# A change to a kernel

A Trainium2 kernel in raw Bass. Each change is traced through the code before it is run; then its result is given, and at the end why.

## The inputs

From the reference program:

~~~python
D_MODEL = 1024
BATCH = 1
SEQ = 256
DEPTH = 2
N_MEM = 256
HEAD_DIM = 64
ROPE_THETA = 500000.0
ROPE_FRACTION = 4
RMS_EPS = 1e-6
NEG_INF = -1e30
TINY = 1e-20
DSA_HEADS = 8
DSA_IDX_HEADS = 8
DSA_IDX_DIM = 32
DSA_TOPK = 256
DSA_QBLOCK = 128
MOBA_HEADS = 8
MOBA_BLOCK = 256
MOBA_TOPK = 3
MOBA_QBLOCK = 32
NSA_HEADS = 16
NSA_GROUPS = 4
NSA_CMP_LEN = 32
NSA_CMP_STRIDE = 16
NSA_SEL_LEN = 64
NSA_SEL_TOPK = 16
NSA_WINDOW = 512
NSA_QBLOCK = 32
NSA_FORCE = 1e4
MEM_HEADS = 4
MEM_HEAD_DIM = 128
D_FF = ((8 * D_MODEL + 3 * 256 - 1) // (3 * 256)) * 256
AB_SIZES = (DSA_HEADS * HEAD_DIM, HEAD_DIM, HEAD_DIM, DSA_IDX_HEADS * DSA_IDX_DIM, DSA_IDX_DIM, DSA_IDX_HEADS, MOBA_HEADS * HEAD_DIM, MOBA_HEADS * HEAD_DIM, MOBA_HEADS * HEAD_DIM)
AB_WIDTH = sum(AB_SIZES)
AB_MIX_WIDTH = (DSA_HEADS + MOBA_HEADS) * HEAD_DIM
C_SIZES = (NSA_HEADS * HEAD_DIM,) + (NSA_GROUPS * HEAD_DIM,) * 6 + (NSA_HEADS * 3,)
C_WIDTH = sum(C_SIZES)
C_MIX_WIDTH = NSA_HEADS * HEAD_DIM
def setup_inputs(seed=0):
    out = dict(first_inputs(seed))
    for name, value in second_inputs(seed + 1).items():
        if name != "x":
            out[name + "_2"] = value
    return out
def setup_inputs(seed=0):
    import zlib
    import numpy as np
    out = dict(_drawn_inputs(seed))
    spreads = {}
    factors = {'norm_mem': 8.0,
     'norm_mem_src': 7.384,
     'dsa_q_norm': 8.0,
     'dsa_k_norm': 8.0,
     'moba_q_norm': 8.0,
     'moba_k_norm': 8.0,
     'nsa_q_norm': 8.0,
     'nsa_kcmp_norm': 8.0,
     'nsa_ksel_norm': 8.0,
     'nsa_kwin_norm': 8.0,
     'nsa_cmp_pos_k': 7.731,
     'mem_q_norm': 8.0,
     'mem_k_norm': 8.0,
     'gm_ln_b_2': 20.39,
     'mla_q_norm_g_2': 8.0,
     'mla_kv_norm_g_2': 4.918,
     'hg_norm_g_2': 23.431,
     'ffn_norm_g_2': 3.654,
     'gm_ln_g_2': 8.0,
     'gm_b_s_2': 2.682,
     'ff_conv_b_2': 8.0}
    for name, (base, spread) in spreads.items():
        noise = np.random.default_rng([zlib.crc32(name.encode()), seed]).standard_normal(out[name].shape)
        drawn = base * np.exp(spread * noise) if base else spread * noise
        out[name] = jnp.asarray(drawn.astype(out[name].dtype))
    for name, factor in factors.items():
        out[name] = (out[name] * factor).astype(out[name].dtype)
    return out
~~~

## The kernel

This version passes the check below. Parts that the changes do not touch are left out, as marked.

~~~python
from contextlib import ExitStack
import numpy as np
import concourse.bass as bass
from concourse import mybir
F32 = mybir.dt.float32
I32 = mybir.dt.int32
ALU = mybir.AluOpType
ACT = mybir.ActivationFunctionType
AX_X = mybir.AxisListType.X
P = 128
TOK = 256
TT = TOK // P
D = 1024
# ... lines 14 to 27 left out
GM_INNER, GM_GROUPS = 2048, 8
# ... lines 29 to 44 left out
def make_plan():
# ... lines 46 to 80 left out
        engines = [lin.freer] * n
# ... lines 82 to 123 left out
        for engine, place in zip(engines, places):
# ... lines 125 to 130 left out
    for g, place in enumerate(used):
# ... lines 132 to 151 left out
ADA_DOWN = (1, 1, 1, 1, 1, 2, 2, 2, 1)
ADA_GMO = (1, 1, 0, 1, 1, 0, 1, 1, 0)
ADA_UP = [(t < FT - 1) + (t in (4, 9, 14)) for t in range(FT)]
ADA_FFN = sum(ADA_UP) + sum(ADA_DOWN)
KBLOCK = 4
ADD_SLOTS = 6
PLAN, FREER, TILES, USED, BANK_WAITS = make_plan()
SLABS = -(-TILES // SLAB)
def tiles_of(lin):
    if lin.kind == "S":
        out = []
        for kind, ns in lin.units:
            if kind == "pair":
                out += [(2 * j + e, n) for n in ns for e in range(2) for j in range(lin.K // 2)]
            else:
                out += [(k, n) for n in ns for k in range(lin.K)]
        return out
    if lin.kind == "T":
        return [(k, n) for p in range(0, lin.N, 4) for k in range(lin.K) for n in range(p, min(p + 4, lin.N))]
    if lin.kind == "V":
        return ([(k, n) for k in range(lin.K) for n in range(4)]
                + [(2 * j + e, n + d) for p in range(4, lin.N, 4) for n in (p, p + 2) for e in range(2)
                   for j in range(lin.K // 2) for d in range(2)])
    return [(k, n) for n in range(lin.N) for k in range(lin.K)]
def offsets(parts):
    at, out = 0, {}
    for name, n in parts:
        out[name] = (at, n)
        at += n
    return out, at
COLS, NCOLS = offsets(
    [(f"{n}{i}", DK) for n in ("norm_mix", "norm_mem", "norm_mem_src", "norm_ffn") for i in range(2)]
    + [(f"{n}{i}", DK) for n in ("mix2_", "ffn2_") for i in range(LAYERS2)] + [("final", DK)]
    + [(f"ada_b{i}", ADA_T) for i in range(LAYERS2)] + [(f"conv_w{i}", 3 * 2 * FT) for i in range(LAYERS2)]
    + [(f"conv_b{i}", 2 * FT) for i in range(LAYERS2)] + [("lb", LAYERS2 * DK), ("hg_norm", 1)]
    + [("pos_k", CMP_LEN), ("pos_v", CMP_LEN)])
NORM_AB = (2 * AB_HEADS + AB_HEADS + 1) * HD
NORM_NSA = (NSA_HEADS + 2 * NSA_GROUPS) * HD
ROWS, NROWS = offsets([("ab", NORM_AB), ("nsa", NORM_NSA), ("kcmp", HD), ("memq0", MEM_DIM), ("memk0", MEM_DIM),
                       ("memq1", MEM_DIM), ("memk1", MEM_DIM), ("mla", MLA_QR + MLA_KVR)])
CONST, NCONST = offsets([("ones", P), ("ident", P), ("freq", 44), ("causal", TT * TOK), ("cmpmask", TT * 16),
# ... lines 193 to 198 stand in the diff
AB_PARTS = ((AB_K, 9), (AB_BQ, 8), (AB_BK, 8))
NS_PARTS = ((NS_Q, 8), (NS_Q + 512, 8), (NS_KS, 8))
HID, TM, QT = 0, 5632, 11008
QRT, KT, KWT, OT, PB, PT, MEMS = QT + 2048, QT + 4096, QT + 6144, QT + 7168, QT + 9216, QT + 10752, QT + 11776
ARENA = MEMS + 2 * DK * TOK
def build(nc, stream, adaw_d, crow_d, xin, memin, cols_d, rows_d, gmrows_d, gmws_d, cmpw_d, consts_d, pos_d, out_d):
    with ExitStack() as ctx:
        def sb(name, shape, dt=F32):
            return ctx.enter_context(nc.sbuf_tensor(name, shape, dt))
        ring = sb("ring", [P, RING * SLAB * P])
        x = sb("x", [P, DK, TOK])
        h = sb("h", [P, DK, TOK])
        cols = sb("cols", [P, NCOLS])
        cst = sb("cst", [P, NCONST])
        rowt = sb("rowt", [P, NORM_AB])
        arena = sb("arena", [P, ARENA])
        rstd = sb("rstd", [P, 2, TOK])
        mod = sb("mod", [P, LAYERS2, ADA_T])
        fin = sb("fin", [P, 2, 2 * DK])
        crow = sb("crow", [P, D])
        adat = sb("adat", [P, ADA_RING, D])
        rope = sb("rope", [P, 2, TT, 44])
        posi = sb("posi", [P, 2 * TT], I32)
        stat = sb("stat", [P, 7, 56])
        att_s = sb("att_s", [P, 3, 3, 2])
        pair01 = ctx.enter_context(nc.psum_tensor("pair01", [P, 2, 512], F32))
        singles = [ctx.enter_context(nc.psum_tensor(f"bank{i}", [P, 512], F32)) for i in (2, 3, 4)]
        pair56 = ctx.enter_context(nc.psum_tensor("pair56", [P, 2, 512], F32))
        bank7 = ctx.enter_context(nc.psum_tensor("bank7", [P, 512], F32))
        banks = [pair01[:, 0, :], pair01[:, 1, :], *singles, pair56[:, 0, :], pair56[:, 1, :], bank7]
        spair = (pair56, pair01)
        SUMB, SB, TB = 4, (5, 6), (7, 3)
        OB = (4, 2)
        LATE = (2, 3)
        GM_MB = (2, 4)
        sems = {}
        def sem(name):
            if name not in sems:
                sems[name] = ctx.enter_context(nc.semaphore(name))
            return sems[name]
        def view(at, *shape):
            n = int(np.prod(shape))
            v = arena[:, at:at + n]
            names = "abcde"[:len(shape)]
            if len(shape) > 1:
                v = v.rearrange(f"p ({' '.join(names)}) -> p {' '.join(names)}", **dict(zip(names[:-1], shape)))
            return v
# ... lines 246 to 257 left out
        qT, qrT, kT, kwT = view(QT, 8, TOK), view(QRT, 8, TOK), view(KT, 8, TOK), view(KWT, 4, TOK)
# ... lines 259 to 261 left out
        rtmp = view(QT, 4, TT, 44)
        memT, mT = view(MEMS, DK, TOK), view(MEMS + DK * TOK, DK, TOK)
        upW = view(TM + 1280, 2, 4, DK // 2, P)
        downW = [[view(TM + 1024 + m * FT // 2 * P, FT // 2, P) for m in range(3)] + [view(at, FT // 2, P)]
                 for at in (QT, MEMS)]
        upT = (view(QT, 4, DK // 2, P), view(MEMS, 4, DK // 2, P))
        downT = view(QT + 6144, 4, FT // 2, P)
        low, high = view(QT + 2048, 2, 8, P), view(MEMS + 2048, 2, 8, P)
        panelW = (view(QT + 6144, 4, DK, P), view(HID, 4, DK, P))
        wide = view(MEMS + 2048, 8, TOK)
        gm_uW, gm_outW = view(QT + 6144, 2, 4, DK // 2, P), [view(QT + 6144 + DK * P * m, DK, P) for m in range(4)]
        gm_outT = view(QT, 4, DK, P)
# ... lines 274 to 288 left out
        gm_lng, gm_lnb = view(QT, GM_INNER), view(QT + 2048, GM_INNER)
        gm_bs = view(QT + 4096, GM_GROUPS, P)
        gm_ws = view(QT + 5120, GM_GROUPS, P)
# ... lines 292 to 313 left out
        def dsa_unit(pair, qt):
            nk = P * (qt + 1)
            return dict(qt=qt, nk=nk, scale=HD ** -0.5, mask=selmask[:, qt, 0:nk], gate=None, dv=HD,
                        s=[[(qT[HD * e:HD * e + HD, pair, qt * P:qt * P + P], kT[HD * e:HD * e + HD, 0, 0:nk])]
# ... lines 318 to 320 left out
        def moba_unit(pair, qt):
            nk = P * (qt + 1)
            return dict(qt=qt, nk=nk, scale=HD ** -0.5, mask=causal[:, qt, 0:nk], gate=None, dv=HD,
                        s=[[(qT[HD * e:HD * e + HD, 4 + pair, qt * P:qt * P + P],
                             kT[HD * e:HD * e + HD, 1 + pair, 0:nk])] for e in range(2)],
# ... lines 326 to 328 left out
        def nsa_units(kind):
            def make(pair, qt):
                g = pair // 2
                gate = [stat[:, 5 + qt, 3 * (2 * pair + e) + kind:3 * (2 * pair + e) + kind + 1] for e in range(2)]
                if kind == 0:
                    return dict(qt=qt, nk=N_CMP, scale=HD ** -0.5, mask=cmpmask[:, qt, 0:N_CMP], gate=gate, dv=HD,
# ... lines 335 to 337 left out
                nk = P * (qt + 1)
                keys, v0 = (kT, NS_VS) if kind == 1 else (kwT, NS_VW)
                return dict(qt=qt, nk=nk, scale=HD ** -0.5, mask=causal[:, qt, 0:nk], gate=gate, dv=HD,
                            s=[[(qrT[HD * e:HD * e + HD, pair, qt * P:qt * P + P],
                                 keys[HD * e:HD * e + HD, g, 0:nk])] for e in range(2)],
# ... lines 343 to 345 left out
        def mem_unit(pair, qt):
            return dict(qt=qt, nk=TOK, scale=MEM_DIM ** -0.5, mask=None, gate=None, dv=MEM_DIM,
# ... lines 348 to 351 left out
        def mla_unit(pair, qt):
            nk = P * (qt + 1)
            s = []
            for e in range(2):
                hd = 2 * pair + e
                s.append([(qT[:, hd, qt * P:qt * P + P], kT[:, hd, 0:nk]),
                          (qrT[HD * e:HD * e + HD, pair, qt * P:qt * P + P], krT[HD * e:HD * e + HD, 0:nk])])
            return dict(qt=qt, nk=nk, scale=192 ** -0.5, mask=causal[:, qt, 0:nk], gate=None, dv=P, s=s,
# ... lines 360 to 362 left out
        def fused(un):
            return un["mask"] is not None and un["nk"] == TOK
# ... lines 365 to 452 left out
        ADDED_AT = {q: n for n, q in enumerate(q for q, pair in enumerate(UP_PAIRS) if pair[2][:3] == "cup")}
        def gm_out_own(name):
            lin = PLAN["gm_u" + name[6:]]
            last = (lin.pair0 + len(lin.pairs) - 1) % 2
            return [gm_outW[m] for m in (2 - 2 * last, 2 * last, 3 - 2 * last, 2 * last + 1)]
        def down_own(name):
            return gm_out_own(name) if name.startswith("gm_out") else downW[name != "down0"]
        FIRST = {}
        for g, place in enumerate(USED):
            if len(place) > 1:
                FIRST[g] = len(FIRST) + 1
        hg_first = [0] + [2 + 4 * lv for lv in range(9)]
        block = ctx.enter_context(nc.Block())
        @block.gpsimd
        def _(pool):
            def rows(n, name, at):
                o, w = ROWS[name]
                pool.dma_start(rowt[:, at:at + w], rows_d[:, o:o + w]).then_inc(sem("rows_in"), 16)
                return at + w
            def ada_tiles(first, last):
                for n in range(first, last):
                    if n >= ADA_RING:
                        pool.wait_ge(sem("ada_done"), n - ADA_RING + 1)
                    pool.dma_start(adat[:, n % ADA_RING, :], adaw_d[n]).then_inc(sem(f"ada_in{n % ADA_RING}"), 16)
            ada_sent, pairs_added = [0], [0]
            def ada(n):
                last = min(ada_sent[0] + n, LAYERS2 * ADA_T)
                ada_tiles(ada_sent[0], last)
                ada_sent[0] = last
            def weights_added(n):
                for q in list(ADDED_AT)[pairs_added[0]:pairs_added[0] + n]:
                    d, slot = UP_PAIRS[q][0] // SLAB + 1, ADDED_AT[q] % ADD_SLOTS
                    r = d % RING
                    pool.wait_ge(sem(f"slab_in{r}"), 16 * (d // RING + 1))
                    half = SLAB * P // 2
                    pool.dma_start(ring[:, r * SLAB * P:r * SLAB * P + half], stream[d][:, half:2 * half],
                                   accum_op=ALU.add).then_inc(sem(f"added{slot}"), 16)
                pairs_added[0] += n
            def conv_rows(i, rows_at=None):
                paired = [ns[0] for ns, _, _ in PLAN[f"cup{i}"].pairs]
                weights_added(sum(t < 5 for t in paired))
# ... lines 494 to 507 stand in the diff
            pool.wait_ge(sem("rows_in"), 16)
            pool.wait_ge(sem("rows_used0"), 1)
            rows(2, "memk0", rows(1, "memq0", 0))
            pool.wait_ge(sem("rows_in"), 48)
            ada(sum(ADA_OUT))
            pool.wait_ge(sem("rows_used1"), 1)
            rows(4, "kcmp", rows(3, "nsa", 0))
            pool.wait_ge(sem("rows_in"), 80)
            ada(ADA_RING + ADA_FFN)
            pool.wait_ge(sem("hid_free"), 1)
            pool.dma_start(view(HID, 2 * CMP_LEN * HD + 2 * HD), cmpw_d).then_inc(sem("cmpw_in"), 16)
            pool.wait_ge(sem("cmpw_in"), 16)
            ada(sum(ADA_NSA.values()))
            pool.wait_ge(sem("rows_used2"), 1)
            rows(6, "memk1", rows(5, "memq1", 0))
            pool.wait_ge(sem("rows_in"), 112)
            ada(sum(ADA_OUT))
            pool.wait_ge(sem("rows_used3"), 1)
            rows(7, "mla", 0)
            pool.wait_ge(sem("rows_in"), 128)
            gm_rows(0)
            ada(ADA_FFN + sum(ADA_GM) + sum(ADA_GMO))
            conv_rows(0)
            ada(sum(ADA_OUT))
            conv_rows(1)
            pool.wait_ge(sem("h_done"), H_DONE["mix2_2"] + TT * DK)
            nc.gpsimd.memset(view(2048 * 4, 4096), 0.0)
            nc.gpsimd.memset(hg_K2[:, :, :], 0.0)
            nc.gpsimd.memset(hg_a[:, 0:2, :, :], 0.0).then_inc(sem("hg_zero"), 1)
            pool.wait_ge(sem("freed_dve"), FREER[PLAN["hg_q"].g0 + PLAN["hg_q"].groups - 1][1])
            nc.gpsimd.memset(hg_Q2[:, :, :], 0.0).then_inc(sem("hg_zero"), 1)
# ... lines 539 to 545 stand in the diff
            def mm(out, lhsT, rhs, start, stop):
                return nc.tensor.matmul(out, lhsT, rhs, start=start, stop=stop)
            def tile(t, n=1):
                d = t // SLAB
                while seen[0] <= d:
                    pe.wait_ge(sem(f"slab_in{seen[0] % RING}"), 16 * (seen[0] // RING + 1))
                    seen[0] += 1
                at = t % (RING * SLAB) * P
                return ring[:, at:at + n * P]
            def release(ins, free, t):
                n = t // SLAB - released[0]
                if n > 0 and free:
                    ins.then_inc(sem("slab_used"), n)
                    released[0] += n
            def bank_free(g):
                for engine, n in BANK_WAITS[g].items():
                    if engine == "dve" and n in HALF_FREED:
                        pe.wait_ge(sem("x_half"), HALF_FREED[n])
                    else:
                        pe.wait_ge(sem("freed_" + engine), n)
            def linear(name, moving, ready=None, after=None, norm=None, head=0, begun=()):
                lin = PLAN[name]
                t, g = lin.tile0, lin.g0
                tail = TAIL if norm is not None else 0
                def whole(n):
                    started = n < AHEAD and len(begun) > 0
                    if not started:
                        bank_free(g + n)
                    ks = [k for k in range(lin.K) if not started or k not in begun]
                    for k in ks:
                        if ready is not None:
                            ready(n, k, 0)
                        last = mm(banks[(g + n) % 2][:, 0:TOK], tile(t + n * lin.K + k), moving(k),
                                  k == 0 and not started, k == ks[-1])
                        release(last, k < lin.K - 1 and not started, t + n * lin.K + k)
                    last.then_inc(sem("mm_done"), 1)
                def half(n, first, i):
                    if i == 0:
                        bank_free(g + n)
                    for k in range(lin.K):
                        if ready is not None:
# ... lines 587 to 590 left out
                        last = mm(bank[:, HALVES[i]], tile(t + n * lin.K + k),
# ... lines 592 to 608 left out
                elif lin.kind == "T":
                    for p in range(0, lin.N, 4):
                        w = min(4, lin.N - p)
                        for tt in range(TT):
                            bank_free(g)
                            for k in range(lin.K):
                                if ready is not None:
                                    ready(p * TT + tt, k, 0)
                                last = mm(banks[g % 2][:, 0:w * P], moving(k)[:, tt * P:tt * P + P],
# ... lines 618 to 624 left out
            def panels(name, ready):
                lin = PLAN[name]
                t, g = lin.tile0, lin.g0
                for tt in range(TT):
                    bank_free(g + tt)
                    for k in range(lin.K):
                        ready(tt, k, 0)
                        last = mm(banks[USED[g + tt][0]][:, :], h[:, k, HALVES[tt]], tile(t + 4 * k, 4), k == 0,
# ... lines 633 to 635 left out
                for u, (t, g) in enumerate(lin.panels):
                    q = u + len(lin.panels) * (name != "gm_v0")
                    own = panelW[u % 2]
                    def product(bank, slot, move, weights, free=None):
                        for j in range(lin.K // 2):
                            ins = mm(banks[bank][:, slot * TOK:slot * TOK + TOK], move(j), weights(j), j == 0,
# ... lines 642 to 665 left out
            def seven(name, moving, sums, ready, sums_done, norm=None, after=None):
                lin = PLAN[name]
                t, g = lin.tile0, lin.g0
                def half(at, i, base, bank, first, before=None):
                    for k in range(lin.K):
# ... lines 671 to 674 left out
                        last = mm(bank[:, HALVES[i]], tile(base + k), moving(k)[:, HALVES[i]], k == 0, k == lin.K - 1)
# ... lines 676 to 679 left out
                def whole(t, g):
                    bank_free(g)
                    for k in range(lin.K):
                        last = mm(banks[USED[g][0]][:, 0:TOK], tile(t + k), moving(k), k == 0, k == lin.K - 1)
                        release(last, k < lin.K - 1, t + k)
                    last.then_inc(sem("mm_done"), 1)
                def pair(p, t, g):
# ... lines 687 to 690 left out
                    def product(bank, slot, stationary, move, check=None, free=None):
                        for j in range(half_k):
                            if check is not None and p == 0:
                                check(j)
                            ins = mm(bank[:, slot * P:slot * P + P], stationary(j), move(j), j == 0, j == half_k - 1)
# ... lines 696 to 756 left out
            def norm_part(name, k):
                pe.wait_ge(sem("sq_done"), SQUARES[name] + k + 1)
                last = mm(banks[SUMB][:, 0:TOK], ones, h[:, k, :] if name != "mem" else mT[:, k, :],
# ... lines 760 to 762 left out
            def norm_sum(name, i):
# ... lines 764 to 767 left out
                mm(out, ones, h[:, 0, HALVES[i]], True, False)
                pe.wait_ge(sem("sq_done"), SQUARES[name] + DK - TAIL + TAIL * (i + 1))
                mm(out, ones, h[:, DK - 1, HALVES[i]], False, True).then_inc(sem("sum_done"), 1)
# ... lines 771 to 786 left out
            def turns(name, ready=None, value=1):
# ... lines 788 to 790 left out
                for j, job in enumerate(jobs, first):
                    if j >= 2:
                        pe.wait_ge(sem("turn_copied"), j - 1)
                    for b, src in enumerate(job["srcs"]):
                        last = nc.tensor.transpose(banks[TB[j % 2]][:, b * P:b * P + P], src, ident)
                    last.then_inc(sem("turned"), 1)
            def memory_products(i):
                emitted = [0]
                def more():
# ... lines 800 to 808 left out
                    last = mm(banks[SPARE][:, 0:w * P], mT[:, k, tt * P:tt * P + P], tile(lin.tile0 + k * w, w),
# ... lines 810 to 814 left out
            def latent_products(n):
# ... lines 816 to 819 left out
                bank_free(g)
                if n < LATE_VALUES:
                    for m in range(lin.N):
                        for k in range(lin.K):
                            last = mm(banks[SPARE][:, m * TOK:m * TOK + TOK], tile(t + m * lin.K + k),
                                      (ckvT if n % 2 else cqT[:, k, :]), k == 0, k == lin.K - 1)
                else:
                    last = mm(banks[SPARE][:, :], ckvT[:, HALVES[n - LATE_VALUES]], tile(t, 4), True, True)
                last.then_inc(sem("mm_done"), 1)
            def latent_read(u):
                if u == U_MLA[0] + 2 * TT:
                    pe.wait_ge(sem("freed_act"), FREER[PLAN["mla_knb"].g0][1])
                if u == U_MLA[0] + 3 * TT:
                    pe.wait_ge(sem("freed_act"), FREER[PLAN["mla_knc"].g0][1])
            def memory_read(i):
                lin = PLAN[f"memva{i}"]
                pe.wait_ge(sem("freed_act"), FREER[lin.g0 + lin.groups - 1][1])
            def projection_ahead(name, last_unit, early, late):
                lin = PLAN[name]
                steps = [(n, k) for n in range(AHEAD) for k in early] + [(n, k) for n in range(AHEAD) for k in late]
                done = [0]
                def more(count):
                    for n, k in steps[done[0]:done[0] + count]:
                        if done[0] == 0:
                            pe.wait_ge(sem("scores_read"), last_unit)
                            pe.wait_ge(sem("o_read"), last_unit - 4)
                        if done[0] == AHEAD * len(early):
                            pe.wait_ge(sem("o_read"), last_unit - 2)
                        if k == early[0]:
                            bank_free(lin.g0 + n)
                        ins = mm(banks[(lin.g0 + n) % 2][:, 0:TOK], tile(lin.tile0 + n * lin.K + k), oT[:, k, :],
                                 k == early[0], False)
                        release(ins, True, lin.tile0)
                        done[0] += 1
                return more
            def attention(first, last_unit, between=None, operands=None, behind=None, drain=None):
                if behind is None:
                    behind = 1 if between is None else 0
                def scores(u):
                    un = units[u]
                    if operands is not None:
# ... lines 861 to 870 stand in the diff
                    nk = un["nk"]
                    pe.wait_ge(sem("p_done"), u + 1)
                    if u > behind:
                        pe.wait_ge(sem("pT_copied"), u - behind)
                    tb = banks[TB[u % 2 * behind]]
                    if nk < P:
                        for e in range(2):
                            ins = mm(tb[0:nk, e * TOK:e * TOK + P], pb[:, u % 3, e, 0:nk], ident, True, True)
                    else:
                        for e in range(2):
                            for kt in range(nk // P):
                                ins = nc.tensor.transpose(tb[:, (2 * e + kt) * P:(2 * e + kt + 1) * P],
                                                          pb[:, u % 3, e, kt * P:kt * P + P], ident)
                    ins.then_inc(sem("pT_done"), 1)
                def values(u):
                    un = units[u]
                    kp = min(un["nk"], P)
                    if u == U_MLA[0] + 2 * TT:
                        pe.wait_ge(sem("freed_act"), FREER[PLAN["mla_vb"].g0 + TT - 1][1])
                    pe.wait_ge(sem("pT_copied"), u + 1)
                    if u >= 2:
                        pe.wait_ge(sem("o_read"), u - 1)
                    ob = banks[OB[u % 2]]
                    for e in range(2):
                        vs = un["v"][e]
                        out = ob[HD * e:HD * e + HD, 0:P] if un["dv"] == HD else ob[:, e * P:e * P + P]
                        for kt, v in enumerate(vs):
                            ins = mm(out, v, pT[0:kp, u % 2, 2 * e + kt, :], kt == 0, kt == len(vs) - 1)
                    ins.then_inc(sem("o_done"), 1)
                scores(first)
                for i in range(first, last_unit + 3):
                    if i + 1 < last_unit:
                        scores(i + 1)
                    if between is not None:
                        between(i - first)
                    if drain is not None and i >= last_unit:
                        drain((4, 4, 4)[i - last_unit])
                    if behind and first <= i - 2 < last_unit:
                        turn_p(i - 2)
                    if i - 3 >= first:
                        values(i - 3)
# ... lines 912 to 931 left out
            def memory(i, norm):
                linear(f"memq{i}", lambda k: h[:, k, :], h_ready(f"mem{i}", "T"))
                lin = PLAN[f"memvb{i}"]
                def values(first, end):
                    for n in range(first, end):
# ... lines 937 to 939 left out
                        last = mm(banks[USED[lin.g0 + tt][0]][:, 0:lin.N * P], mT[:, k, HALVES[tt]],
# ... lines 941 to 957 left out
            def body():
                pe.wait_ge(sem("ones_set"), 1)
                for n, k in enumerate((0, 1, 4, 5)):
                    pe.wait_ge(sem("first_added"), n // 2 + 1)
                    last = mm(banks[SUMB][:, 0:TOK], ones, h[:, k, :], n == 0, n == 3)
                last.then_inc(sem("sum_done"), 1)
                pe.wait_ge(sem("const_in"), 16)
                def idx_batch(b):
                    if b >= 1:
                        pe.wait_ge(sem("idx_relu"), 2 * b)
                    for i in range(2):
                        for a in range(2):
                            r = 32 * (2 * (b % 2) + a)
                            last = mm(banks[SB[a]][:, i * TOK:i * TOK + TOK], qrT[r:r + 32, i, b // 2 * P:b // 2 * P + P],
# ... lines 972 to 1005 left out
                def compress():
                    pe.wait_ge(sem("cmpw_in"), 16)
                    pe.wait_ge(sem("blk_done"), 2)
                    for kv, w1 in enumerate((w1k, w1v)):
                        for l in range(CMP_LEN):
                            for e in range(2):
                                last = mm(banks[SB[e]][0:HD, kv * 64:kv * 64 + 2 * N_CMP],
# ... lines 1013 to 1015 left out
                def compress_out():
                    pe.wait_ge(sem("cmp_silu"), 1)
                    mm(banks[SB[1]][0:NSA_GROUPS * N_CMP, 128:128 + HD],
                       h1[0:HD, 0, :, :].rearrange("p g n -> p (g n)"), w2[0:HD, 0, :], True, True)
                    for g in range(NSA_GROUPS):
                        last = mm(banks[SB[1]][0:N_CMP, 192 + g * HD:192 + (g + 1) * HD], h1[0:HD, 1, g, :],
                                  w2[0:HD, 1, :], True, True)
                    last.then_inc(sem("cmp2_done"), 1)
                def nsa_between(group):
# ... lines 1025 to 1030 left out
                    if group == 7:
                        pe.wait_ge(sem("kcmp_normed"), 1)
                        mm(banks[SB[0]][:, 256:256 + NSA_GROUPS * N_CMP],
# ... lines 1034 to 1055 left out
                for i in range(LAYERS2):
                    hin = (lambda k: h[:, k, :])
                    if i % 3 == 0:
                        n3 = i // 3
                        panels(f"gm_v{i}", h_ready(f"mix2_{i}", "T"))
                        def mix(m):
                            if m == 0:
                                pe.wait_ge(sem("gm_v_normed"), 1 + n3)
                            if m >= 2:
                                pe.wait_ge(sem("gm_mix_read"), GM_GROUPS * n3 + m - 1)
                            for f in (2 * m, 2 * m + 1):
                                for c in range(TT):
                                    at = TOK * (f % 2) + P * c
                                    last = mm(banks[GM_MB[m % 2]][:, at:at + P], gm_v[:, c, f * P:f * P + P],
                                              gm_ws[:, m, :], True, True)
# ... lines 1071 to 1076 left out
                        seven(f"gm_out{i}", lambda k: gm_u[:, k, :], gm_outT,
                              lambda at, k, half: pe.wait_ge(sem("gm_mixed"), GM_GROUPS * n3 + k // 2 + 1),
# ... lines 1079 to 1099 left out
                    else:
# ... lines 1101 to 1104 left out
                        def level(lv):
# ... lines 1106 to 1108 left out
                            for kb, qb in ([(0, 1)] if lv == 0 else [(0, 0), (1, 1)]):
                                for q4 in range(2):
                                    if n >= 4:
                                        pe.wait_ge(sem("hg_read"), n - 3)
                                    for e in range(4):
                                        hd = 4 * q4 + e
                                        last = mm(banks[HGB[n % 4]][:, e * P:e * P + P], K[:, hd, kb * P:kb * P + P],
# ... lines 1116 to 1119 left out
                        def heads_out(q4):
                            for t in range(TT):
                                for e in range(4):
# ... lines 1123 to 1125 left out
                                    if t == 0:
                                        last = mm(out, hg_a[:, 0, hd, :], v[0], True, True)
                                    else:
                                        mm(out, hg_a[:, 2, hd, :], v[0], True, False)
                                        last = mm(out, hg_a[:, 1, hd, :], v[1], False, True)
# ... lines 1131 to 1197 left out
        def _(act):
# ... lines 1199 to 1245 left out
            def turn_copies(name):
                first, jobs = turn_sets[name]
                for j, job in enumerate(jobs, first):
# ... lines 1249 to 1257 left out
            def attention(first, last_unit, between=None):
                def probs(u):
                    un = units[u]
                    act.wait_ge(sem("max_done"), u + 1)
                    for e in range(2):
                        p = pb[:, u % 3, e, 0:un["nk"]]
                        ins = nc.scalar.activation(p, p, ACT.Exp, bias=att_s[:, u % 3, 0, e:e + 1],
                                                   scale=-1.0 if fused(un) else 1.0,
                                                   accum_out=att_s[:, u % 3, 1, e:e + 1])
                    ins.then_inc(sem("exp_done"), 1)
                def copy_p(u):
                    un = units[u]
                    nk = un["nk"]
# ... lines 1271 to 1274 left out
                    if nk == TOK:
                        ins = nc.scalar.copy(pT[:, u % 2, :, :].rearrange("p a q -> p (a q)"), tb[:, :])
                    else:
                        kp = min(nk, P)
# ... lines 1279 to 1343 left out
            def body():
# ... lines 1345 to 1419 left out
                for i in range(LAYERS2):
                    if i % 3 == 0:
                        gelu = ACT.Gelu_apprx_tanh
                        n3 = i // 3
# ... lines 1424 to 1428 left out
                        for u, (_, g) in enumerate(lin.panels):
                            act.wait_ge(sem("panel_first"), len(lin.panels) * n3 + u + 1)
# ... lines 1431 to 1437 left out
                        def deviations(t):
                            if t == 0:
                                act.wait_ge(sem("gm_mean"), 1 + n3)
                            for c in range(2):
                                if 2 * t + c >= 2:
                                    act.wait_ge(sem("gm_sq"), 4 * n3 + 2 * t + c - 1)
# ... lines 1444 to 1450 left out
                        for kind, ns in lin.units:
# ... lines 1452 to 1466 left out
                            if ns[0] == 1:
                                roots("gm_var", 1 + n3, stat[:, 4, 4:4 + TT], P, 1.0 / GM_INNER, "gm_root")
# ... lines 1469 to 1504 left out
                    else:
# ... lines 1506 to 1513 left out
                        for p, (ns, _, g) in enumerate(lin.pairs):
# ... lines 1515 to 1523 left out
                        for p, (_, _, g) in enumerate(PLAN["hg_q"].pairs):
# ... lines 1525 to 1562 left out
        def _(dve):
# ... lines 1564 to 1792 left out
            def attention(first, last_unit, between=None):
                def maxima(u):
                    un = units[u]
                    nk = un["nk"]
                    s = spair[u % 2][:, :, 0:nk]
                    p = pb[:, u % 3, :, 0:nk]
# ... lines 1799 to 1801 left out
                    if fused(un):
                        for e in range(2):
                            ins = V.tensor_tensor_reduce(out=p[:, e, :], in0=s[:, e, :], in1=un["mask"],
                                                         scale=-un["scale"], scalar=3e38, op0=ALU.add, op1=ALU.min,
# ... lines 1806 to 1809 left out
                    if un["mask"] is None:
                        ins = V.tensor_scalar(p, s, un["scale"], None, ALU.mult)
                    else:
                        ins = V.scalar_tensor_tensor(p, s, un["scale"],
                                                     un["mask"].unsqueeze(1).broadcast_to([P, 2, nk]),
# ... lines 1815 to 1818 left out
                def weights(u):
                    un = units[u]
# ... lines 1821 to 1823 left out
                    for e in range(2):
                        p = pb[:, u % 3, e, 0:un["nk"]]
                        if un["gate"] is None:
                            ins = V.tensor_scalar(p, p, r[:, e:e + 1], None, ALU.mult)
                        else:
                            ins = V.tensor_scalar(p, p, r[:, e:e + 1], un["gate"][e], ALU.mult, ALU.mult)
                    ins.then_inc(sem("p_done"), 1)
                def outputs(u):
                    un = units[u]
                    dve.wait_ge(sem("o_done"), u + 1)
                    ob = banks[OB[u % 2]]
                    src = ob[:, 0:P] if un["dv"] == HD else ob[:, 0:TOK].rearrange("p (e q) -> p e q", e=2)
                    if un["add"]:
                        dve.wait_ge(sem("o_read"), u + 1 - 2 * TT * NSA_GROUPS)
                        ins = V.tensor_tensor(un["out"], src, un["out"], ALU.add)
                    else:
                        ins = V.tensor_copy(un["out"], src)
# ... lines 1841 to 2056 left out
            def body():
# ... lines 2058 to 2060 left out
                for n, k in enumerate((0, 4)):
# ... lines 2062 to 2273 left out
                lin = PLAN["nsa_in"]
                dve.wait_ge(sem("freed_dve"), FREER[lin.g0 + lin.groups - 1][1])
                V.engine_nop().then_inc(sem("nsa_gate_in"), 1)
                dve.wait_ge(sem("nsa_gates"), 1)
                gv = stat[:, 5:7, 0:48].rearrange("p t (h c) -> p t h c", c=3)
                for t in range(TT):
                    link(V.tensor_scalar(gv[:, t, :, 0], gv[:, t, :, 0], const("cmpvalid")[:, t:t + 1], None, ALU.mult))
                attention(U_NSA[0][0], U_NSA[2][1], lambda n: memory_keys(1, n - (U_NSA[2][1] - U_NSA[0][0])))
                memory(1, lambda: residual("nsa_out", "mem1", col("norm_mem1", 0, DK), None, ada_tiles(ADA_OUT)))
                V.engine_nop().then_inc(sem("gm_free"), 1)
                up_tiles(1)
                down1_ada = ada_tiles(ADA_DOWN)
                def down1_between(n):
                    down1_ada(n)
                    if n == 8:
                        modulation(0, 0)
                residual("down1", "mix2_0", fin[:, 0, DK:2 * DK], None, down1_between, high)
                for i in range(LAYERS2):
                    gate, gain = fin[:, 0, 0:DK], fin[:, 1, DK:2 * DK]
                    modulation(i, 1)
                    if i % 3 == 0:
                        n3 = i // 3
                        lin = PLAN[f"gm_v{i}"]
                        units_done = len(lin.panels) * n3
                        def panel_weights(u):
                            four_sums(lin.panels[u][0], DK, [panelW[u % 2][:, m] for m in range(4)]
                                      ).then_inc(sem("panel_summed"), 1)
                        def panel_out(u, g):
                            dve.wait_ge(sem("first_copied"), FIRST[g])
                            dve.wait_ge(sem("panel_mid"), units_done + u + 1)
                            dve.wait_ge(sem("gm_gelu"), 2 * (units_done + u))
                            second = pair56[:, :, :].rearrange("p b (s q) -> p (b s) q", q=TOK)[:, 1:3, :]
                            middle, last = (banks[b].rearrange("p (s q) -> p s q", q=TOK) for b in (7, 3))
                            link(V.tensor_tensor(wide[:, 0:5:4, :], second, wide[:, 7:8, :].broadcast_to([P, 2, TOK]),
                                                 ALU.add))
                            link(V.tensor_tensor(wide[:, 5:7, :], middle, wide[:, 4:5, :].broadcast_to([P, 2, TOK]),
                                                 ALU.add))
                            V.tensor_tensor(wide[:, 3, :], middle[:, 0, :], wide[:, 6, :], ALU.add
                                            ).then_inc(sem("panel_read"), 1)
                            dve.wait_ge(sem("mm_done"), g + 1)
                            V.tensor_tensor(wide[:, 1:3, :], last, wide[:, 5:7, :], ALU.add
                                            ).then_inc(sem("freed_dve"), 1)
# ... lines 2316 to 2322 stand in the diff
                        for u, (_, g) in enumerate(lin.panels):
                            panel_out(u, g)
                            if u == 0:
                                panel_weights(2)
                            for _ in range(ADA_GM[u] if i == 0 else 0):
                                ada_tile()
                        dve.wait_ge(sem("freed_act"), FREER[lin.g0 + TT - 1][1])
                        dve.wait_ge(sem("gm_gelu"), 2 * (units_done + len(lin.panels)))
                        total, mean, var, inv = (stat[:, 4, TT * j:TT * j + TT] for j in range(4))
                        link(V.tensor_reduce(total, stat[:, 3, 0:8].rearrange("p (t q) -> p t q", t=TT), AX_X, ALU.add))
                        V.tensor_scalar(mean, total, -1.0 / GM_INNER, None, ALU.mult).then_inc(sem("gm_mean"), 1)
                        up_weights()
                        up_weights()
                        dve.wait_ge(sem("gm_sq"), 4 * (1 + n3))
                        V.tensor_reduce(var, stat[:, 3, 8:12].rearrange("p (t q) -> p t q", t=TT), AX_X, ALU.add
                                        ).then_inc(sem("gm_var"), 1)
                        dve.wait_ge(sem("gm_root"), 1 + n3)
                        link(V.reciprocal(inv, var))
                        for t in range(TT):
                            link(V.scalar_tensor_tensor(gm_v[:, t, :], gm_v[:, t, :], mean[:, t:t + 1], gm_lng,
                                                        ALU.add, ALU.mult))
                            ins = V.scalar_tensor_tensor(gm_v[:, t, :], gm_v[:, t, :], inv[:, t:t + 1], gm_lnb,
                                                         ALU.mult, ALU.add)
                        ins.then_inc(sem("gm_v_normed"), 1)
                        lin = PLAN[f"gm_u{i}"]
                        def mixed(m):
                            j = GM_GROUPS * n3 + m
                            dve.wait_ge(sem("gm_mix"), j + 1)
                            if m >= 2:
                                dve.wait_ge(sem("gm_mixed"), j - 1)
                            s = banks[GM_MB[m % 2]][:, :].rearrange("p (a t) -> p a t", t=P)
                            V.tensor_tensor(gm_t2[:, m % 2], s, gm_bs[:, m, :].unsqueeze(1).broadcast_to(
                                [P, 2 * TT, P]), ALU.add).then_inc(sem("gm_mix_read"), 1)
                        def gated(m):
                            j = GM_GROUPS * n3 + m
                            dve.wait_ge(sem("gm_mix_read"), j + 1)
                            if 2 * m in GM_PAIRED:
                                dve.wait_ge(sem("gm_gated"), len(lin.pairs) * n3 + GM_PAIRED.index(2 * m) + 1)
                            else:
                                dve.wait_ge(sem("freed_act"), FREER[lin.at[2 * m + 1]][1])
                            u = gm_u[:, 2 * m:2 * m + 2, :].rearrange("p f (c t) -> p (f c) t", c=TT)
                            V.tensor_tensor(u, u, gm_t2[:, m % 2], ALU.mult).then_inc(sem("gm_mixed"), 1)
                        def mixed_sums(b):
                            j, w = PLAN[f"gm_out{i}"].ktiles[b]
                            dve.wait_ge(sem("gm_mixed"), GM_GROUPS * n3 + j + w)
                            moving_sums(gm_u, gm_outT, j, w)
                        for p, (_, _, g) in enumerate(lin.pairs):
                            if p >= 2:
                                dve.wait_ge(sem("gm_gated"), len(lin.pairs) * n3 + p - 1)
# ... lines 2372 to 2388 left out
                    elif i % 3 == 1:
# ... lines 2390 to 2392 left out
                        for w, (name, a, b) in enumerate((("mla_q", 0, MLA_QR), ("mla_kv", MLA_QR, 384))):
# ... lines 2394 to 2421 left out
                    else:
# ... lines 2423 to 2451 left out
                        for p, (_, _, g) in enumerate(lin.pairs):
# ... lines 2453 to 2457 left out
                        for p, (ns, _, g) in enumerate(PLAN["hg_q"].pairs):
# ... lines 2459 to 2565 left out
                    if i == 2:
                        V.engine_nop().then_inc(sem("gm_free"), 1)
# ... lines 2568 to 2580 left out
def pack_stream(parts):
    out = np.zeros((SLABS, P, SLAB, P), np.float32)
    flat = out.transpose(0, 2, 1, 3)
    for name, w in parts.items():
# ... lines 2585 to 2591 left out
        for i, (kk, nn) in enumerate(tiles_of(lin)):
# ... lines 2593 to 2599 left out
def constants():
# ... lines 2601 to 2613 left out
    parts = {"ident": np.eye(P), "ones": np.ones((P, P)), "causal": causal, "cmpmask": cmpmask, "cmpvalid": valid,
             "freq": np.broadcast_to(freq, (P, 44)), "levels": np.stack(lv, 1), "tri": s <= t}
    return np.ascontiguousarray(np.concatenate(
        [np.asarray(parts[name], np.float32).reshape(P, -1) for name in CONST], axis=1))
def kernel(**inputs):
# ... lines 2619 to 2625 left out
    parts = {"ab_in": np.concatenate([iq, ik, iw, np.zeros((D, 88), np.float32), av, ak, aq, bq, bk, bv], 1), "ab_out": a["ab_w_out"][0],
             "nsa_in": np.concatenate([kc, vc, q, ks, kw, vs, vw, gt], 1), "nsa_out": a["nsa_w_out"][0]}
    for i in range(2):
        parts[f"memk{i}"], parts[f"memva{i}"], parts[f"memvb{i}"] = np.split(a["mem_w_kv"][i], (512, 768), axis=1)
        parts[f"memq{i}"], parts[f"memo{i}"] = a["mem_w_q"][i], a["mem_w_o"][i]
        parts[f"up{i}"], parts[f"down{i}"] = a["ffn_w_in"][i], a["ffn_w_out"][i]
    for i in range(LAYERS2):
        parts[f"cup{i}"], parts[f"cdown{i}"] = a["ff_w_up_2"][i], a["ff_w_down_2"][i]
        if i % 3 == 0:
            w = a["gm_w_in_2"][i // 3]
            parts[f"gm_u{i}"], parts[f"gm_v{i}"], parts[f"gm_out{i}"] = w[:, :2048], w[:, 2048:], a["gm_w_out_2"][i // 3]
    qb = a["mla_w_qb_2"][0].reshape(MLA_QR, MLA_HEADS, 192)
    kvb = a["mla_w_kvb_2"][0].reshape(MLA_KVR, MLA_HEADS, 256)
    parts["mla_q"], parts["mla_kv"] = np.split(a["mla_w_a_2"][0], (MLA_QR,), axis=1)
    parts["mla_o"] = a["mla_w_o_2"][0]
    parts["mla_qr"] = qb[:, :, 128:].reshape(MLA_QR, -1)
    for n, (lo, hi) in {"a": (0, 4), "b": (4, 6), "c": (6, 8)}.items():
        parts["mla_qn" + n], parts["mla_kn" + n] = (w[:, lo:hi, :128].reshape(w.shape[0], -1) for w in (qb, kvb))
    parts["mla_va"], parts["mla_vb"] = (kvb[:, lo:lo + 4, 128:].reshape(MLA_KVR, -1) for lo in (0, 4))
    parts["hg_q"], parts["hg_f"], parts["hg_v"], parts["hg_g"] = np.split(a["hg_w_in_2"][0], 4, axis=1)
    parts["hg_o"] = a["hg_w_o_2"][0]
# ... lines 2647 to 2673 left out
    arrays = {
        "stream": pack_stream(parts),
# ... lines 2676 to 2691 left out
~~~

## The check

Each version is built for the chip and then run in the instruction-level simulator with its race detector on. The run must end, and the outputs must be finite and agree with the reference within bounds. A version can fail by a data race, a semaphore race, a deadlock, NaN or inf, wrong values, a read of memory that it has not written, or a refusal by the build. The simulator fills memory that was never written with NaN and refuses most reads of bytes that still belong to an earlier tile.

## Change 1, to the kernel above

~~~diff
--- before.py
+++ after.py
@@ -193,6 +193,7 @@
                          ("cmpvalid", TT), ("levels", 8 * P), ("tri", P)])
 CONST_EARLY = CONST["causal"][0]
 GMROW = 2 * GM_INNER + GM_GROUPS * P
+GM_PIECES = 5
 AB_IQ, AB_IK, AB_IW, AB_AV, AB_K, AB_Q, AB_BQ, AB_BK, AB_BV = 0, 256, 288, 384, 448, 512, 1024, 1536, 2048
 AB_V = 2560
 NS_KC, NS_VC, NS_Q, NS_KS, NS_KW, NS_VS, NS_VW, NS_G = 0, 256, 512, 1536, 1792, 2048, 2304, 2560
@@ -494,14 +495,23 @@
                 for t in range(FT):
                     if t >= 1 and t + 4 in paired:
                         weights_added(1)
-                    if t == 3 and rows_at is not None:
-                        gm_rows(rows_at)
+                    if rows_at is not None and t >= 3 and t % 3 == 0:
+                        gm_piece(rows_at, t // 3 - 1)
                     ada(ADA_CONV[i][t])
                 ada(sum(ADA_DOWN))
             def gm_rows(j):
                 pool.wait_ge(sem("gm_free"), 1 + j)
                 pool.dma_start(view(QT, GMROW), gmrows_d[j]).then_inc(sem("gm_in"), 16)
                 pool.dma_start(gm_ws, gmws_d[j]).then_inc(sem("gm_in"), 16)
+            def gm_piece(j, n):
+                if n == 0:
+                    pool.wait_ge(sem("gm_free"), 1 + j)
+                if n < GM_PIECES:
+                    w = GMROW // GM_PIECES
+                    pool.dma_start(view(QT, GMROW)[:, n * w:(n + 1) * w], gmrows_d[j][:, n * w:(n + 1) * w]
+                                   ).then_inc(sem("gm_in"), 16)
+                else:
+                    pool.dma_start(gm_ws, gmws_d[j]).then_inc(sem("gm_in"), 16)
             pool.wait_ge(sem("slab_in1"), 16)
             pool.dma_start(crow[:, :], crow_d).then_inc(sem("crow_in"), 16)
             rows(0, "ab", 0)
@@ -539,7 +549,7 @@
             ada(sum(ADA_OUT))
             conv_rows(2, 1)
             conv_rows(3)
-            pool.wait_ge(sem("gm_in"), 64)
+            pool.wait_ge(sem("gm_in"), 32 + 16 * (GM_PIECES + 1))
         @block.tensor
         def _(pe):
             seen, released = [0], [0]
@@ -861,10 +871,11 @@
                         operands(u)
                     if u >= 2:
                         pe.wait_ge(sem("scores_read"), u - 1)
-                    for e in range(2):
-                        parts = un["s"][e]
-                        for i, (q, k) in enumerate(parts):
-                            ins = mm(spair[u % 2][:, e, 0:un["nk"]], q, k, i == 0, i == len(parts) - 1)
+                    parts = len(un["s"][0])
+                    for i in range(parts):
+                        for e in range(2):
+                            q, k = un["s"][e][i]
+                            ins = mm(spair[u % 2][:, e, 0:un["nk"]], q, k, i == 0, i == parts - 1)
                     ins.then_inc(sem("scores_done"), 1)
                 def turn_p(u):
                     un = units[u]
@@ -2316,7 +2327,7 @@
                         dve.wait_ge(sem("h_done"), H_DONE[f"mix2_{i}"] + TT * DK)
                         moving_sums(h, upT[1], 0, DK // 2)
                         panel_weights(0)
-                        dve.wait_ge(sem("gm_in"), 32 * (1 + n3))
+                        dve.wait_ge(sem("gm_in"), 32 + (16 * (GM_PIECES + 1) if n3 else 0))
                         link(V.tensor_tensor(gm_ws, gm_ws, const("tri").unsqueeze(1).broadcast_to(
                             [P, GM_GROUPS, P]), ALU.mult))
                         panel_weights(1)
~~~

### Trace

1. The hunks in order.
 - Constants: `GM_PIECES = 5` is added after `GMROW`.
 - `conv_rows`: the single `gm_rows(rows_at)` at `t == 3` becomes `gm_piece(rows_at, t // 3 - 1)` at every `t >= 3` divisible by 3. It touches the pool queue, `gm_free` and `gm_in`.
 - New helper `gm_piece(j, n)`: column slices of `view(QT, GMROW)` for `n < 5`, otherwise `gm_ws`, each adding 16 to `gm_in`.
 - End of the pool block: the last wait changes from 64 to `32 + 16 * (GM_PIECES + 1)`.
 - PE `scores(u)`: the loops over head `e` and part `i` are exchanged. It touches `pair56` and `pair01`.
 - DVE at the gm layers: the wait changes from `32 * (1 + n3)` to `32 + (16 * (GM_PIECES + 1) if n3 else 0)`.

2. Does the slicing cover the rows? `GMROW = 2 * GM_INNER + GM_GROUPS * P` = 4096 + 1024 = 5120. `w = GMROW // GM_PIECES` = 1024 with no remainder. The slices are 0:1024, 1024:2048, and so on up to 4096:5120. Source and destination carry the same slice, fp32 on both sides, in SBUF and DRAM, so the DMA is legal from the pool queue. `gm_lng`, `gm_lnb` and `gm_bs` at QT, QT+2048 and QT+4096 are all written. Coverage closes.

3. The trip count of `for t in range(FT)` needs FT, whose definition is left out. `D_FF` = ((8192 + 767) // 768) * 256 = 11 * 256 = 2816, and 2816 / 128 = 22. The arena layout agrees: `HID, TM = 0, 5632`, and 22 * 256 = 5632. `ADA_UP` names `t in (4, 9, 14)` and `t < FT - 1`, which is consistent with 22. So t runs from 0 to 21.

4. The trips of `conv_rows(2, 1)` by hand:
 - t=3: n=0, waits `gm_free` >= 2, then piece 0, `gm_in` total 48.
 - t=6: n=1, piece 1, 64.
 - t=9: n=2, piece 2, 80.
 - t=12: n=3, piece 3, 96.
 - t=15: n=4, piece 4, 112.
 - t=18: n=5, the `else` branch, `gm_ws` from `gmws_d[1]`, 128.
 - t=21: n=6, again `else`, because the test is `if n < GM_PIECES` and nothing bounds n above. `gm_ws` is loaded a second time, total 144.
 The starting 32 comes from the two DMAs of `gm_rows(0)`. The constants expect 32 + 96 = 128, so one whole DMA is extra.

5. Are the two `gm_ws` loads ordered? Both are issued by pool, to the same bytes QT+5120 to QT+6143. Between them stand `ada(ADA_CONV[i][t])` for t = 18, 19, 20 and possibly `weights_added(1)`. Their waits are on `ada_done` and on `slab_in{r}`; neither is a wait on `gm_in`. In `ada_tiles`, the `ada_done` wait concerns the reuse of `adat` slots. `ADA_CONV` itself is left out, but no value in it can introduce a `gm_in` wait. The Trainium skill's page on DMA says that two DMAs through the same engine are not ordered: a later descriptor completing shows that the earlier has read, not that it has written, and only a wait on the completion semaphore orders them. So the write at t=21 is unordered with the write at t=18. That is a write against write on the same SBUF bytes. Both bring identical values, but the accesses still overlap without order.

6. Does the DVE consumer make it worse? For n3 = 1 it waits `gm_in` >= 128 and then does `V.tensor_tensor(gm_ws, gm_ws, const("tri")...)` in place. Seven DMAs can contribute 112 above the 32. A threshold of 96 above the base can be reached by six complete ones, or by five complete ones and partial counts from the t=18 and t=21 loads. Hence the wait proves neither that the t=18 load landed nor that the t=21 load landed. The in-place multiply can overlap the second load. If the second load lands afterwards, the triangular mask is erased and `mix` reads unmasked weights. Unless another wait orders DVE after both loads first, this is another data race, and the wait itself can be met by different increments, a semaphore race. Both would be met later than step 5, since DVE arrives at this line only in layer 3.

7. Is it possible that DVE is ordered after the seventh DMA some other way? Pool issues later `ada` tiles that DVE consumes through `ada_in`, but those completions are separate semaphores and do not prove completion of the `gm_ws` load. No printed line closes it.

8. Does the n3 = 0 wait hold? It is 32, equal to the two DMAs of `gm_rows(0)`. The next `gm_in` increment comes only after `pool.wait_ge(sem("gm_free"), 2)`. The second `gm_free` increment is `V.engine_nop().then_inc(sem("gm_free"), 1)` under `if i == 2`, after DVE has passed layer 0. It closes.

9. Do the later pieces meet another user of QT to QT+6143? Previously all of them were released by the same `gm_free` wait at t=3 and had to stay intact until layer 3. The region was already reserved for that whole span, so a later write inside the span meets no printed new user. Neighbouring views: `upW` starts at TM+1280 = 6912 and takes 4096 words, ending at 11008 = QT; `downT` starts at QT+6144. Both are outside.

10. Can the pool deadlock? The only wait in the new helper is `gm_free` at n = 0, at the same t=3 as before. The final pool wait of 128 is below the total of 144, so it is always met. It no longer covers all seven loads, but there is no hang.

11. The PE hunk. For an ordinary unit there is one part per head, so the order stays e0, e1. For `mla_unit` both heads have two parts: the order was e0i0, e0i1, e1i0, e1i1 and becomes e0i0, e1i0, e0i1, e1i1. Could the interleaved `start` clear another group's bits? The zero region is one 2 KiB bank per the Trainium skill's PSUM page. `pair56` and `pair01` are `[P, 2, 512]` in F32, so head e occupies its own bank; e1's start clears only bank e=1. The accumulation of e0 survives.

12. Row tiles in the same hunk: part 1 uses partitions 64e to 64e+63 of `qrT` and `krT`, e0 in rows 0-63 to bank 0 and e1 in rows 64-127 to bank 1. Different banks, so no collision between row tiles. `ins` at the end is e1's last part; matmuls complete in program order, so `scores_done` still covers all four. The hunk closes.

13. Weighing. The slicing, the PE exchange and the n3 = 0 wait are sound. The fault is the seventh trip at t=21. First met is the unordered second DMA write to `gm_ws` against the t=18 write, present on every schedule because no wait on `gm_in` lies between. Then come, unless another wait orders DVE after both loads first, the unsound threshold of 128 against 144 and the race with the DVE multiply. Wrong values would require the late landing and are less likely to be reported first. The forecast is a data race, with a semaphore race as the nearest alternative.

Verdict before the run: it fails with a data race (chance of passing: 5 in 100).

### Result

The version failed with a data race.

~~~text
RaceCondition: Single-core race (core 0)
WRITE(arena) without proper synchronization with prior op WRITE(arena) that updates gm_in to 128, but this WRITE only waited on gm_in >= 112. Both are SDMA packets (numbered per (queue, engine) ring, over the whole run, in the order their producers registered them): prior is packets on SWDGE queue 0 (qPoolDynamic) engines 0,1,2,3,4,5,6,7,8,9,10,11,12,13,14,15 (#258 on engine 0); current is packets on SWDGE queue 0 (qPoolDynamic) engines 0,1,2,3,4,5,6,7,8,9,10,11,12,13,14,15 (#261 on engine 0): same ring (engine 0), but no packet from #258 up to (not including) #261 carries DMB or WB, and a bit [cut]
Prior Instruction I-568 :  PL DMACopy out=[dt.float32@arena_set+16128:[[26880, 128], [1, 1024]]] in=[dt.float32@gmws_dram_set+131072:[[1024, 128], [1, 1024]]] queue=qPoolDynamic mode=Copy oob_is_err=True cce_op=AluOpType.bypass single_packet=False ant_dge_precooked=False  update:S[gm_in]+=16
Current Instruction I-573 :  PL DMACopy out=[dt.float32@arena_set+16128:[[26880, 128], [1, 1024]]] in=[dt.float32@gmws_dram_set+131072:[[1024, 128], [1, 1024]]] queue=qPoolDynamic mode=Copy oob_is_err=True cce_op=AluOpType.bypass single_packet=False ant_dge_precooked=False  update:S[gm_in]+=16
~~~

## Trying a fix

Steps 4 and 5: prior I-568 is the `gm_ws` load at t=18, raising `gm_in` to 128; current I-573, credited with 112, is its repeat at t=21. The message is cut. The repair must drop the repeat; bounding `gm_piece` restores the total of 128 both waits assume.

~~~diff
--- before.py
+++ after.py
@@ -511,5 +511,5 @@
                     pool.dma_start(view(QT, GMROW)[:, n * w:(n + 1) * w], gmrows_d[j][:, n * w:(n + 1) * w]
                                    ).then_inc(sem("gm_in"), 16)
-                else:
+                elif n == GM_PIECES:
                     pool.dma_start(gm_ws, gmws_d[j]).then_inc(sem("gm_in"), 16)
             pool.wait_ge(sem("slab_in1"), 16)
~~~

At t=21, n is 6 and nothing is issued. Six loads to disjoint bytes remain, so `gm_in` ends at 32 + 96 = 128; the waits in DVE and pool then need every load complete. The wait for 32 stays ordered before the second `gm_free` increment. A remaining risk is a left-out user of the arena that meets the later pieces, though the single load at t=3 had reserved those bytes. A pass is expected. Chance of passing: 90 in 100.

The patched version passed the check.

The run confirms the bound in `gm_piece`: the patched version passed, though it was not run on a chip. It cures the fault by dropping the repeat, adds no wait and keeps the pieces and the PE exchange; no run tested either alone. "must drop the repeat" is too strong: a `gm_in` wait between the two loads, with totals of 144, would order them too. "the single load at t=3" was two DMAs in `gm_rows`.

## Why change 1 failed

The rule is in the Trainium skill's DMA page: one ring does not order a later write after an earlier one; a completion count does. Before the change, `t == 3` fired once and `gm_rows` wrote each byte once.

Harm on a chip is unsettled (not run). The two writes carry identical data; damage needs some load to land after DVE's wait for 128 has passed, for instance the repeat after the triangular multiply, and DVE's `ada_in` waits, which might prevent this, are left out.

The trace in hindsight. Steps 4 and 5 decided it. The reason in steps 5 and 13 is too short, though. The message credits the write with `gm_in >= 112` although pool has no `gm_in` wait there, so order can also come indirectly. An `ada_done` wait for a tile sent after the t=18 load could have ordered the two writes, and `ADA_RING` and `ADA_CONV`, which decide that, are left out. The message shows that the order did not reach 128.

Step 7 is false in saying later `ada_in` completions "do not prove completion of the `gm_ws` load". By the DMA page, SWDGE posts from all 16 engines, and each increment lands only after every earlier write of that engine, across its queues. A full count of a later tile does prove it. So step 6's overlap with the multiply rests on whether DVE waits on such a tile first, which the left-out lines decide.

The failing run settles the two writes. It does not test the 128 against 144 threshold or the multiply. In the patched version neither arises, since six loads give exactly 128. The PE exchange stands in it too and passed with the rest.

To carry over. When one transfer is split into pieces issued from a loop, count every trip up to the loop's last index and look for bytes that two trips write: such a repeat must be dropped, or ordered after the first write has landed, for instance by a wait on its count or through other waits. Then check for each wait that an increment beyond its constant is ordered after the wait or after the increments that it counts.
